# A change to a kernel

A Trainium2 kernel in Tile. Each change is traced through the code before it is run; then its result is given, and at the end why.

## The inputs

From the reference program:

~~~python
D_MODEL = 1024
BATCH = 1
SEQ = 512
DEPTH = 2
CTX_LEN = 256
GRID_W = 64
EPS = 1e-6
N_MOD = 9
D_FF = 2816
FNET_GROUPS = 4
FNET_GROUP_DIM = 128
FNET_DIM = FNET_GROUPS * FNET_GROUP_DIM
NA_HEADS = 8
NA_HEAD_DIM = 64
NA_DIM = NA_HEADS * NA_HEAD_DIM
NA_KH = 8
NA_KW = 16
AB_IN_DIM = FNET_DIM + 3 * NA_DIM
AB_OUT_DIM = FNET_DIM + NA_DIM
MLA_HEADS = 8
MLA_NOPE = 128
MLA_ROPE = 64
MLA_V = 128
MLA_Q_RANK = 384
MLA_KV_RANK = 128
MLA_IN_DIM = MLA_Q_RANK + MLA_KV_RANK + MLA_ROPE
ROPE_BASE = 10000.0
Q_BLOCK = 128
N_EVEN = (DEPTH + 1) // 2
N_ODD = DEPTH // 2
kernel_name = "hybrid_fnet_natten_mla_macaron_dit"
_drawn_inputs = setup_inputs
def setup_inputs(seed: int = 0) -> dict:
    key = jax.random.key(seed)
    ks = jax.random.split(key, 24)
    f32 = jnp.float32
    def nrm(k, shape, std):
        return jax.random.normal(k, shape, f32) * std
    return {
        "x": nrm(ks[0], (BATCH, SEQ, D_MODEL), 1.0),
        "c": nrm(ks[1], (BATCH, D_MODEL), 1.0),
        "ctx": nrm(ks[2], (BATCH, CTX_LEN, D_MODEL), 1.0),
        "c_ctx": nrm(ks[3], (D_MODEL,), 1.0),
        "ada_w": nrm(ks[4], (DEPTH, D_MODEL, N_MOD * D_MODEL), 0.5 * D_MODEL ** -0.5),
        "ada_b": nrm(ks[5], (DEPTH, N_MOD * D_MODEL), 0.02),
        "norm_g": 1.0 + nrm(ks[6], (DEPTH, 3, D_MODEL), 0.02),
        "ffn_w_gate": nrm(ks[7], (DEPTH, 2, D_MODEL, D_FF), D_MODEL ** -0.5),
        "ffn_w_up": nrm(ks[8], (DEPTH, 2, D_MODEL, D_FF), D_MODEL ** -0.5),
        "ffn_w_down": nrm(ks[9], (DEPTH, 2, D_FF, D_MODEL), D_FF ** -0.5),
        "ab_w_in": nrm(ks[10], (N_EVEN, D_MODEL, AB_IN_DIM), D_MODEL ** -0.5),
        "ab_rpb": nrm(ks[11], (N_EVEN, NA_HEADS, 2 * NA_KH - 1, 2 * NA_KW - 1), 0.1),
        "ab_w_out": nrm(ks[12], (N_EVEN, AB_OUT_DIM, D_MODEL), AB_OUT_DIM ** -0.5),
        "mla_w_in": nrm(ks[13], (N_ODD, D_MODEL, MLA_IN_DIM), D_MODEL ** -0.5),
        "mla_g_q": 1.0 + nrm(ks[14], (N_ODD, MLA_Q_RANK), 0.02),
        "mla_g_kv": 1.0 + nrm(ks[15], (N_ODD, MLA_KV_RANK), 0.02),
        "mla_w_uq": nrm(ks[16], (N_ODD, MLA_Q_RANK, MLA_HEADS * (MLA_NOPE + MLA_ROPE)), MLA_Q_RANK ** -0.5),
        "mla_w_uk": nrm(ks[17], (N_ODD, MLA_KV_RANK, MLA_HEADS * MLA_NOPE), MLA_KV_RANK ** -0.5),
        "mla_w_uv": nrm(ks[18], (N_ODD, MLA_KV_RANK, MLA_HEADS * MLA_V), MLA_KV_RANK ** -0.5),
        "mla_w_o": nrm(ks[19], (N_ODD, MLA_HEADS * MLA_V, D_MODEL), (MLA_HEADS * MLA_V) ** -0.5),
        "final_g": 1.0 + nrm(ks[20], (D_MODEL,), 0.02),
    }
def setup_inputs(seed=0):
    import zlib
    import numpy as np
    out = dict(_drawn_inputs(seed))
    spreads = {}
    factors = {'ctx': 2.76,
     'norm_g': 8.0,
     'ab_rpb': 8.0,
     'mla_g_q': 8.0,
     'mla_g_kv': 8.0,
     'final_g': 2.956}
    for name, (base, spread) in spreads.items():
        noise = np.random.default_rng([zlib.crc32(name.encode()), seed]).standard_normal(out[name].shape)
        drawn = base * np.exp(spread * noise) if base else spread * noise
        out[name] = __import__('jax').numpy.asarray(drawn.astype(out[name].dtype))
    for name, factor in factors.items():
        out[name] = (out[name] * factor).astype(out[name].dtype)
    return out
~~~

## The kernel

This version passes the check below. Parts that the changes do not touch are left out, as marked.

~~~python
from contextlib import ExitStack, contextmanager
import numpy as np
import concourse.bass as bass
import concourse.tile as tile
from concourse import mybir
from concourse.masks import make_identity
F32 = mybir.dt.float32
F32R = mybir.dt.float32r
AF = mybir.ActivationFunctionType
ALU = mybir.AluOpType
AX = mybir.AxisListType
P = 128
D = 1024
KD = D // P
SEQ = 512
CTX = 256
T = SEQ + CTX
FF = 2816
NF = FF // P
EPS = 1e-6
NEG = -1e30
LAT = (0, SEQ, 0)
CTXG = (SEQ, CTX, 1)
BOTH = (LAT, CTXG)
HALVES = ((0, 256, 0), (256, 256, 0))
NH = 260
NC = 130
def _program(tc, A, stages=None):
    nc = tc.nc
    es = ExitStack()
    PS = bass.MemoryType.PSUM
# ... lines 32 to 39 stand in the diff
    @contextmanager
    def psum_scope(**tags):
        with ExitStack() as st:
            old = dict(psum)
            for tag, bufs in tags.items():
                psum[tag] = pool("ps_" + tag, bufs, st, space=PS)
            yield
            psum.clear()
            psum.update(old)
    def bgt():
        return psum["bg"].tile([P, 1024], F32, name="bg")
    def smt(tag="sm"):
        return psum[tag].tile([P, 512], F32, name=tag)
    ident = const.tile([P, P], F32, name="ident")
    make_identity(nc, ident)
    ones = const.tile([P, P], F32, name="ones")
    nc.vector.memset(ones, 1.0)
    eps = const.tile([P, 1], F32, name="eps")
    nc.vector.memset(eps, EPS)
    def cload(name, shape):
        t = const.tile(shape, F32, name="c_" + name)
        nc.scalar.dma_start(t, A[name])
        return t
    cond = cload("cond", [P, KD, 2])
    adab = cload("ada_b", [P, 2, 9 * KD, 2])
    ng = cload("norm_g", [P, 6, KD, 2])
    fg = cload("final_g", [P, KD])
    gq = cload("mla_g_q", [P, 3])
# ... lines 68 to 78 stand in the diff
        nc.scalar.copy(onesel[:, v, :, v:v + 1], ones[:, 0:4].rearrange("p (a b) -> p a b", b=1))
    xk = []
    for k in range(KD):
        xk.append(const.tile([P, T], F32, name=f"x{k}"))
    def xload(k, g):
        sl = slice(g[0], g[0] + g[1])
        nc.sync.dma_start(xk[k][:, sl], A["xT"][k][:, sl])
    mod = [[const.tile([P, KD, 2], F32, name=f"mod{l}_{m}") for m in range(9)] for l in range(2)]
    amul = [[const.tile([P, KD, 2], F32, name=f"am{l}_{j}") for j in range(3)] for l in range(2)]
# ... lines 88 to 101 stand in the diff
            nc.vector.scalar_tensor_tensor(amul[l][j], mod[l][m], 1.0, ng[:, 3 * l + j],
# ... lines 103 to 156 stand in the diff
        for i, s in enumerate(srcs):
            if i == 0:
                nc.scalar.activation(acc[:, :n], s, AF.Square)
            else:
                sq = np_.tile([P, 512], F32, name="sq", bufs=2)
                nc.scalar.activation(sq[:, :n], s, AF.Square)
                adder.tensor_tensor(acc[:, :n], acc[:, :n], sq[:, :n], op=ALU.add)
        nt = n // P
        pst = smt(tag)
        for i in range(nt):
            nc.tensor.matmul(pst[:, i:i + 1], acc[:, i * P:(i + 1) * P], ones[:, 0:1], start=True, stop=True)
        st = tiny.tile([P, 12], F32, name="st")
        v, r, y = st[:, 0:nt], st[:, 4:4 + nt], st[:, 8:8 + nt]
        nc.vector.tensor_scalar(v, pst[:, 0:nt], 1.0 / dim, EPS, op0=ALU.mult, op1=ALU.add)
        nc.scalar.activation(r, pst[:, 0:nt], AF.Sqrt, scale=1.0 / dim, bias=eps)
        nc.vector.reciprocal(r, r)
        nc.vector.tensor_tensor(y, r, r, op=ALU.mult)
        nc.vector.tensor_tensor(y, y, v, op=ALU.mult)
        nc.vector.tensor_scalar(y, y, -0.5, 1.5, op0=ALU.mult, op1=ALU.add)
        nc.vector.tensor_tensor(r, r, y, op=ALU.mult)
        dg = np_.tile([P, 512], F32, name="dg", bufs=1)
        for i in range(nt):
            nc.vector.tensor_scalar(dg[:, i * P:(i + 1) * P], ident, st[:, 4 + i:5 + i], None, op0=ALU.mult)
        pb = smt(tag)
        nc.tensor.matmul(pb[:, :n], ones, dg[:, :n], start=True, stop=True)
        return pb
    def norm(l, j, groups, hh, hl, np_):
        a = amul[l][j]
        sh = mod[l][3 * j]
        def one(t0, n, v, tag):
            with tc.high_priority(offset=400):
                pb = rms_rows([xk[k][:, t0:t0 + n] for k in range(KD)], n, D, np_, nc.gpsimd, tag)
            for k in range(KD):
                s = slice(t0, t0 + n)
                tmp = np_.tile([P, 512], F32, name="tmp", bufs=2)
                nc.vector.scalar_tensor_tensor(tmp[:, :n], xk[k][:, s], a[:, k, v:v + 1], pb[:, :n],
                                               op0=ALU.mult, op1=ALU.mult)
                hi, lo = hx(hh, k, t0, n), hx(hl, k, t0, n)
                nc.scalar.activation(hi, tmp[:, :n], AF.Identity, bias=sh[:, k, v:v + 1])
                nc.vector.scalar_tensor_tensor(lo, tmp[:, :n], sh[:, k, v:v + 1], hi.bitcast(F32),
# ... lines 197 to 206 stand in the diff
            order = [(k, groups[0], b) for k in range(KD) for b in both]
            order += [(k, g, b) for g in groups[1:] for b in both for k in range(KD)]
# ... lines 209 to 226 stand in the diff
    def hpool(stack):
        hp = [pool(f"hp{g}", 1, stack) for g in range(2)]
        out = []
        for z in "hl":
            out.append([[hp[g].tile([P, n], F32R, name=f"h{z}{g}{k}") for k in range(KD)]
                        for g, n in enumerate((SEQ, CTX))])
# ... lines 233 to 304 stand in the diff
        st = ExitStack()
        ap = pool("ap", 4, st, side="right")
        vst = ExitStack()
        a_acts = []
        with ExitStack() as s1:
            np_ = pool("np", 1, s1)
            hh, hl = hpool(s1)
            norm(0, 1, BOTH, hh, hl, np_)
            with ExitStack() as s2:
                tb = pool("tb", 1, s2)
                ft = pool("ft", 1, s2)
                qp = pool("qp", 1, s2)
                cdh = tb.tile([P, 256], F32R, name="cdh")
                cdl = tb.tile([P, 256], F32R, name="cdl")
                cnh = tb.tile([P, 4, 2, NH], F32R, name="cnh")
# ... lines 320 to 336 stand in the diff
                    proj(p, w, hh, hl, BOTH, group_major)
                    return p
                def qk(c, which, pq=None):
                    if pq is None:
                        pq, = project([4 + 4 * which + c])
                    qh = qp.tile([P, T], F32R, name="qh")
                    ql = qp.tile([P, T], F32R, name="ql")
                    if which == 0:
                        nc.scalar.activation(qh, pq[:, :T], AF.Copy, scale=0.125)
                        nc.vector.scalar_tensor_tensor(ql, pq[:, :T], 0.125, qh.bitcast(F32),
                                                       op0=ALU.mult, op1=ALU.subtract)
                        for i, t in enumerate((qh, ql)):
# ... lines 349 to 356 left out
                def fourier(pu):
# ... lines 358 to 360 left out
                    ah = ap.tile([P, T], F32R, name="ah")
                    al = ap.tile([P, T], F32R, name="al")
                    for (base, nt, ch, cl, m, half) in ((0, 4, cnh, cnl, NH, 260), (SEQ, 2, cch, ccl, NC, 129)):
# ... lines 364 to 374 left out
                        for z in (1, 0):
                            for tt in range(nt):
                                cs = slice(tt * 256 + z * P, tt * 256 + (z + 1) * P)
# ... lines 378 to 382 left out
                        a32 = np_.tile([P, 512], F32, name="sq", bufs=2)
# ... lines 384 to 387 left out
                    a_acts.append((ah, al))
                for g in range(4):
                    pq = None
                    if g == 0:
                        pu, pq = project([0, 4], True)
                        tables()
                    else:
                        pu, = project([g])
                    fourier(pu)
                    qk(g, 0, pq)
                    qk(g, 1)
            vp = pool("vp", 1, vst, side="right")
            V = vp.tile([P, 6, 8, P], F32R, name="V")
            for half in range(2):
                wv = [wload(A["ab_v"][half, kk]) for kk in range(2)]
                for tp2 in range(3):
                    pv = smt()
# ... lines 405 to 414 stand in the diff
                        hs = slice(4 * half, 4 * half + 4)
                        split(V[:, tt, hs, 0:64], V[:, tt, hs, 64:128], src)
        return st, ap, a_acts, vst, V, dq, dk
    def na(state):
        st, ap, a_acts, vst, V, dq, dk = state
        gate = mod[0][5]
        with ExitStack() as s3:
            kp = pool("kp", 3, s3)
            np2 = pool("np2", 3, s3)
            pp = pool("pp", 2, s3)
            op = pool("op", 1, s3)
            lo_h, hi_h = slice(0, 64), slice(64, 128)
            def stacks(c, e):
                hs = slice(64 * e, 64 * e + 64)
# ... lines 429 to 536 left out
                ah = ap.tile([P, T], F32R, name="ah")
                al = ap.tile([P, T], F32R, name="al")
# ... lines 539 to 559 left out
    def mla():
        gate = mod[1][5]
        scale = 192.0 ** -0.5
        lo_h, hi_h = slice(0, 64), slice(64, 128)
        with ExitStack() as st:
# ... lines 565 to 586 left out
            with ExitStack() as s1:
# ... lines 588 to 601 left out
                pb = rms_rows(zq, SEQ, 384, np_, nc.gpsimd)
# ... lines 603 to 609 left out
                pr, = zproj([4], BOTH)
                zr = zp.tile([P, T], F32, name="zr")
                nc.scalar.copy(zr, pr[:, :T])
                for (t0, n, v) in BOTH:
                    s = slice(t0, t0 + n)
                    pb = rms_rows([kv32[:, s]], n, 128, np_)
                    nc.vector.scalar_tensor_tensor(kv32[:, s], kv32[:, s], gkv[:, 0:1], pb[:, :n],
                                                   op0=ALU.mult, op1=ALU.mult)
                split(kvh, kvl, kv32)
                kr32 = zp.tile([P, SEQ], F32, name="kr32")
                rope(kr32, zr[:, 0:SEQ], zp)
                split(krh[:, 0:SEQ], krl[:, 0:SEQ], kr32)
                split(krh[:, SEQ:T], krl[:, SEQ:T], zr[:, SEQ:T])
                ptk = bgt()
                for i in range(6):
                    nc.tensor.transpose(ptk[:, i * P:(i + 1) * P], kv32[:, i * P:(i + 1) * P], ident)
                split(cth.rearrange("p a b -> p (a b)"), ctl.rearrange("p a b -> p (a b)"), ptk[:, :T])
            qa = pool("qa", 1, st)
            bp = pool("bp", 2, st)
            up = pool("up", 2, st)
            qall = []
# ... lines 631 to 644 stand in the diff
                    for e in range(2):
                        es_ = slice(e * 512, (e + 1) * 512)
# ... lines 647 to 654 stand in the diff
                    rope(r32, zr_, qp)
                    qre = qa.tile([P, SEQ], F32R, name=f"qre{c}")
                    qro = qa.tile([P, SEQ], F32R, name=f"qro{c}")
                    nc.scalar.copy(qre[lo_h], r32[lo_h])
                    nc.scalar.copy(qro[hi_h], r32[hi_h])
                    nc.vector.tensor_tensor(qre[hi_h], r32[lo_h], qre[lo_h].bitcast(F32), op=ALU.subtract)
                    nc.vector.tensor_tensor(qro[lo_h], r32[hi_h], qro[hi_h].bitcast(F32), op=ALU.subtract)
# ... lines 662 to 671 stand in the diff
                    queries(c)
# ... lines 673 to 683 stand in the diff
                    qr = hi_h if e else lo_h
                    qs = qro if e else qre
                    ah = ap.tile([P, SEQ], F32R, name="ah")
                    al = ap.tile([P, SEQ], F32R, name="al")
                    for hb in range(2):
                        pTh = pp.tile([P, 6, 256], F32R, name="pTh")
                        pTl = pp.tile([P, 6, 256], F32R, name="pTl")
                        for b2 in range(2):
                            b = 2 * hb + b2
                            bs = slice(b * P, (b + 1) * P)
                            b2s = slice(b2 * P, (b2 + 1) * P)
                            qc = slice(e * 512 + b * P, e * 512 + (b + 1) * P)
                            ps = bgt()
                            for (t0, n, v) in BOTH:
                                s = slice(t0, t0 + n)
                                o = ps[:, s]
# ... lines 700 to 728 left out
                        cs = slice(e * P, (e + 1) * P)
# ... lines 730 to 734 left out
            for c in range(4):
                acts = attend(c)
                wts = [wload(A["mla_o"][2 * c + i]) for i in range(2)]
                if c < 3:
                    down(acts, wts, gate, (LAT,))
                else:
                    for hv in HALVES:
                        down(acts, wts, gate, (hv,))
    def final():
        with ExitStack() as st:
            np_ = pool("np", 1, st)
            fp = pool("fp", 4, st)
            for (t0, n, v) in HALVES:
                sl = slice(t0, t0 + n)
                pb = rms_rows([xk[k][:, sl] for k in range(KD)], n, D, np_, nc.gpsimd, "sm" if t0 else "nr")
                for k in range(KD):
                    o = fp.tile([P, 512], F32, name="o")
                    nc.vector.scalar_tensor_tensor(o[:, :n], xk[k][:, sl], fg[:, k:k + 1], pb[:, :n],
                                                   op0=ALU.mult, op1=ALU.mult)
                    nc.sync.dma_start(A["out"][k][:, sl], o[:, :n])
    if stages and stages[0] != "f0":
# ... lines 756 to 762 stand in the diff
                    for m in range(9):
                        for _ in gemv(l, m, gp):
                            pass
    todo = stages or ("f0", "m0", "f1", "f2", "m1", "f3")
# ... lines 767 to 773 stand in the diff
        with psum_scope(sm=2, ss=3, tps=2, po=1):
# ... lines 775 to 783 stand in the diff
            ffn(1, 1, (LAT,), HALVES)
        final()
    es.close()
def _perm(a):
    return a.reshape(8, 64, -1).transpose(1, 0, 2).reshape(512, -1)
def _tables():
    t = {}
    d = np.arange(128, dtype=np.float64)
    ang = 2 * np.pi * ((d[:, None] * d[None]) % 128) / 128
    t["t_cd"] = np.concatenate([np.cos(ang), np.sin(ang)], 1).astype(np.float32)
    tp = np.arange(512)
# ... lines 795 to 801 stand in the diff
    t["t_cc"] = cc.reshape(2, 128, 2 * NC).transpose(1, 0, 2).reshape(128, 4 * NC).astype(np.float32)
    half = 32
    inv = np.float32(10000.0) ** (-np.arange(0, half, 2, dtype=np.float32) / np.float32(half))
    row = (nat // 64).astype(np.float32)
    col = (nat % 64).astype(np.float32)
    ar = (row[:, None] * inv[None]).astype(np.float32)
    ac = (col[:, None] * inv[None]).astype(np.float32)
    ang = np.concatenate([ar, ar, ac, ac], 1).astype(np.float64)
    sgn = np.concatenate([-np.ones(16), np.ones(16), -np.ones(16), np.ones(16)])
    cos = np.cos(ang).T.astype(np.float32)
    sin = (np.sin(ang) * sgn).T.astype(np.float32)
# ... lines 813 to 815 left out
def _na_bias(rpb):
    out = np.full((8, 128, 2, 256), NEG, np.float32)
# ... lines 818 to 837 left out
def _layout(i):
    A = {}
# ... lines 840 to 872 left out
def kernel(**inputs):
# ... lines 874 to 877 left out
    A = {n: nc.dram_tensor("in_" + n, a.shape, F32, kind="ExternalInput").ap() for n, a in arrays.items()}
    A["out"] = nc.dram_tensor("out", (KD, P, SEQ), F32, kind="ExternalOutput").ap()
# ... lines 880 to 884 left out
~~~

## The check

Each version is built for the chip and then run in the instruction-level simulator with its race detector on. The run must end, and the outputs must be finite and agree with the reference within bounds. A version can fail by a data race, a semaphore race, a deadlock, NaN or inf, wrong values, a read of memory that it has not written, or a refusal by the build. The simulator fills memory that was never written with NaN and refuses most reads of bytes that still belong to an earlier tile. Tile gives a tile its slot at its first write; tiles of one tag take their slots in the order in which the code first writes them, while other ready work may be reordered; a deadlock over slots is found when the kernel is built.

## Change 1, to the kernel above

~~~diff
--- before.py
+++ after.py
@@ -32,8 +32,8 @@
     def pool(name, bufs, stack=es, **kw):
         return stack.enter_context(tc.tile_pool(name=name, bufs=bufs, **kw))
     const = pool("const", 1)
-    w32p = pool("w32p", 3)
-    wp = pool("wp", 4)
+    w32p = pool("w32p", 6)
+    wp = pool("wp", 8)
     dram = pool("dram", 1, space=bass.MemoryType.DRAM)
     tiny = pool("tiny", 6)
     psum = {}
@@ -68,11 +68,13 @@
     gkv = cload("mla_g_kv", [P, 1])
     sc = const.tile([P, KD, 2], F32, name="sc")
     nc.scalar.activation(sc, cond, AF.Silu)
-    sel = const.tile([P, KD, 4, 32], F32R, name="sel")
-    nc.vector.memset(sel.bitcast(F32), 0.0)
-    for q in range(4):
-        nc.scalar.copy(sel[:, :, q, 0:2], sc)
-        nc.vector.tensor_tensor(sel[:, :, q, 2:4], sc, sel[:, :, q, 0:2].bitcast(F32), op=ALU.subtract)
+    def make_sel(p):
+        sel = p.tile([P, KD, 4, 32], F32R, name="sel")
+        nc.vector.memset(sel.bitcast(F32), 0.0)
+        for q in range(4):
+            nc.scalar.copy(sel[:, :, q, 0:2], sc)
+            nc.vector.tensor_tensor(sel[:, :, q, 2:4], sc, sel[:, :, q, 0:2].bitcast(F32), op=ALU.subtract)
+        return sel
     onesel = const.tile([P, 2, 4, 32], F32R, name="onesel")
     nc.vector.memset(onesel.bitcast(F32), 0.0)
     for v in range(2):
@@ -88,14 +90,26 @@
     def split(hi, lo, src, eng=None):
         nc.scalar.copy(hi, src)
         (eng or nc.vector).tensor_tensor(lo, src, hi.bitcast(F32), op=ALU.subtract)
-    def wload(src, cols=1024, pool=None, ring=None):
-        pool = pool or wp
-        w = (ring or w32p).tile([P, 1024], F32, name="w32")
-        nc.sync.dma_start(w[:, :cols], src)
-        hi = pool.tile([P, 1024], F32R, name="whi", bufs=None if pool is wp else 2)
-        lo = pool.tile([P, 1024], F32R, name="wlo", bufs=None if pool is wp else 2)
-        split(hi[:, :cols], lo[:, :cols], w[:, :cols])
+    def wsplit(src, cols=512):
+        hi = wp.tile([P, 512], F32R, name="whi")
+        lo = wp.tile([P, 512], F32R, name="wlo")
+        split(hi[:, :cols], lo[:, :cols], src)
         return hi, lo
+    def wraw(src, ring=None):
+        w = (ring or w32p).tile([P, 512], F32, name="w32")
+        w = w[:, :src.shape[-1]]
+        nc.sync.dma_start(w, src)
+        return w
+    def wload(src, ring=None):
+        cols = src.shape[-1]
+        out = []
+        for c in range(0, cols, 512):
+            n = min(512, cols - c)
+            out.append(wsplit(wraw(src[:, c:c + n], ring), n))
+        return out
+    def wcols(w, c0, n=P):
+        t, o = divmod(c0, 512)
+        return [z[:, o:o + n] for z in w[t]]
     def mod_done(l, m):
         j, kind = divmod(m, 3)
         if kind == 1:
@@ -103,54 +117,73 @@
                                            op0=ALU.add, op1=ALU.mult)
         if kind == 2 and j != 1:
             nc.vector.tensor_scalar(mod[l][m], mod[l][m], 0.5, None, op0=ALU.mult)
-    def mod_spread(l, m, ps, ncol, tpool):
-        t = tpool.tile([P, 1024], F32, name="gt", bufs=1)
+    def mod_spread(l, m, ps, ncol, tpool, half=None):
+        cols = 1024 if half is None else 512
+        k0 = 4 * (half or 0)
+        ks = slice(k0, k0 + cols // P)
+        t = tpool.tile([P, cols], F32, name="gt", bufs=1)
         nc.vector.transpose(t, ps)
         tv = t.rearrange("p (n q j) -> p n q j", q=4, j=32)
         for q in range(4):
             r = slice(32 * q, 32 * q + 32)
-            o = mod[l][m][r]
-            nc.vector.tensor_tensor(o, tv[r, :, q, 0:2], adab[r, l, m * KD:(m + 1) * KD, :], op=ALU.add)
+            o = mod[l][m][r, ks]
+            nc.vector.tensor_tensor(o, tv[r, :, q, 0:2], adab[r, l, m * KD + ks.start:m * KD + ks.stop, :],
+                                    op=ALU.add)
             if ncol == 4:
                 nc.vector.tensor_tensor(o, o, tv[r, :, q, 2:4], op=ALU.add)
-        mod_done(l, m)
-    def gemv_first(tpool, ring):
+        if half != 0:
+            mod_done(l, m)
+    def gemv_first(sel, tpool, ring):
         for m in (1, 0):
             ps = bgt()
             for k in range(KD):
-                wh, wl = wload(A["ada_w"][0, k * P:(k + 1) * P, m * D:(m + 1) * D], ring=ring)
+                w = wload(A["ada_w"][0, k * P:(k + 1) * P, m * D:(m + 1) * D], ring=ring)
                 xload(k, LAT if m == 1 else CTXG)
                 st_ = sel[:, k].rearrange("p a b -> p (a b)")
                 for half in range(2):
                     c = slice(half * 512, (half + 1) * 512)
-                    nc.tensor.matmul(ps[:, c], st_, wh[:, c], start=(k == 0), stop=False)
-                    nc.tensor.matmul(ps[:, c], st_, wl[:, c], start=False, stop=(k == KD - 1))
+                    nc.tensor.matmul(ps[:, c], st_, w[half][0], start=(k == 0), stop=False)
+                    nc.tensor.matmul(ps[:, c], st_, w[half][1], start=False, stop=(k == KD - 1))
             mod_spread(0, m, ps, 4, tpool)
+    def graw(src, p):
+        w = p.tile([P, 512], F32, name="gw", bufs=2)
+        nc.sync.dma_start(w, src)
+        return w
     def gemv(l, m, acc_pool):
-        acc = [acc_pool.tile([P, 1024], F32, name=f"gacc{v}", bufs=1) for v in range(2)]
-        for k in range(KD):
-            w = w32p.tile([P, 1024], F32, name="w32")
-            nc.sync.dma_start(w, A["ada_w"][l, k * P:(k + 1) * P, m * D:(m + 1) * D])
+        for half in range(2):
+            cols = slice(m * D + half * 512, m * D + (half + 1) * 512)
+            acc = [acc_pool.tile([P, 512], F32, name=f"gacc{v}", bufs=1) for v in range(2)]
+            for k in range(KD):
+                w = graw(A["ada_w"][l, k * P:(k + 1) * P, cols], acc_pool)
+                for v in range(2):
+                    if k == 0:
+                        nc.vector.tensor_scalar(acc[v], w, sc[:, k, v:v + 1], None, op0=ALU.mult)
+                    else:
+                        nc.vector.scalar_tensor_tensor(acc[v], w, sc[:, k, v:v + 1], acc[v],
+                                                       op0=ALU.mult, op1=ALU.add)
+                if k < KD - 1:
+                    yield
+            ps = smt("nr")
             for v in range(2):
-                if k == 0:
-                    nc.vector.tensor_scalar(acc[v], w, sc[:, k, v:v + 1], None, op0=ALU.mult)
-                else:
-                    nc.vector.scalar_tensor_tensor(acc[v], w, sc[:, k, v:v + 1], acc[v],
-                                                   op0=ALU.mult, op1=ALU.add)
-            if k < KD - 1:
-                yield
-        ps = bgt()
-        for v in range(2):
-            hi = wp.tile([P, 1024], F32R, name="whi")
-            lo = wp.tile([P, 1024], F32R, name="wlo")
-            split(hi, lo, acc[v])
-            st_ = onesel[:, v].rearrange("p a b -> p (a b)")
-            for half in range(2):
-                c = slice(half * 512, (half + 1) * 512)
-                nc.tensor.matmul(ps[:, c], st_, hi[:, c], start=(v == 0), stop=False)
-                nc.tensor.matmul(ps[:, c], st_, lo[:, c], start=False, stop=(v == 1))
-        mod_spread(l, m, ps, 2, acc_pool)
-        yield
+                hi, lo = wsplit(acc[v])
+                st_ = onesel[:, v].rearrange("p a b -> p (a b)")
+                nc.tensor.matmul(ps, st_, hi, start=(v == 0), stop=False)
+                nc.tensor.matmul(ps, st_, lo, start=False, stop=(v == 1))
+            mod_spread(l, m, ps, 2, acc_pool, half)
+            yield
+    def gemv_pe(l, m, acc_pool, sel):
+        for half in range(2):
+            cols = slice(m * D + half * 512, m * D + (half + 1) * 512)
+            ps = smt("nr")
+            for k in range(KD):
+                hi, lo = wsplit(graw(A["ada_w"][l, k * P:(k + 1) * P, cols], acc_pool))
+                st_ = sel[:, k].rearrange("p a b -> p (a b)")
+                nc.tensor.matmul(ps, st_, hi, start=(k == 0), stop=False)
+                nc.tensor.matmul(ps, st_, lo, start=False, stop=(k == KD - 1))
+                if k < KD - 1:
+                    yield
+            mod_spread(l, m, ps, 4, acc_pool, half)
+            yield
     def rms_rows(srcs, n, dim, np_, adder=None, tag="sm"):
         adder = adder or nc.vector
         acc = np_.tile([P, 512], F32, name="acc", bufs=2)
@@ -197,10 +230,10 @@
                                                op0=ALU.add, op1=ALU.subtract)
         for i, (t0, n, v) in enumerate(groups):
             one(t0, n, v, "sm" if i else "nr")
-    def mm3(out, whi, wlo, xhi, xlo, first=True, last=True):
-        nc.tensor.matmul(out, whi, xhi, start=first, stop=False)
-        nc.tensor.matmul(out, whi, xlo, start=False, stop=False)
-        nc.tensor.matmul(out, wlo, xhi, start=False, stop=last)
+    def mm3(out, whi, wlo, xhi, xlo, first=True, last=True, more=False):
+        nc.tensor.matmul(out, whi, xhi, start=first, stop=False, skip_group_check=more)
+        nc.tensor.matmul(out, whi, xlo, start=False, stop=False, skip_group_check=more)
+        nc.tensor.matmul(out, wlo, xhi, start=False, stop=last, skip_group_check=more)
     def proj(outs, wts, hh, hl, groups, group_major=False):
         both = list(zip(outs, wts))
         if group_major:
@@ -209,18 +242,16 @@
         else:
             order = [(k, g, b) for k in range(KD) for g in groups for b in both]
         for k, (t0, n, v), (ps, w) in order:
-            c = slice(k * P, (k + 1) * P)
-            mm3(ps[:, t0:t0 + n], w[0][:, c], w[1][:, c], hx(hh, k, t0, n), hx(hl, k, t0, n),
+            mm3(ps[:, t0:t0 + n], *wcols(w, k * P), hx(hh, k, t0, n), hx(hl, k, t0, n),
                 k == 0, k == KD - 1)
-    def down(acts, wts, gate, groups):
+    def down(acts, wts, gate, groups, ds=range(KD)):
         na = len(acts)
-        for d in range(KD):
-            c = slice(d * P, (d + 1) * P)
+        for d in ds:
             pd = [smt() for _ in groups]
             for p, (t0, n, v) in zip(pd, groups):
                 s = slice(t0, t0 + n)
                 for i in range(na):
-                    mm3(p[:, :n], wts[i][0][:, c], wts[i][1][:, c], acts[i][0][:, s], acts[i][1][:, s],
+                    mm3(p[:, :n], *wcols(wts[i], d * P), acts[i][0][:, s], acts[i][1][:, s],
                         i == 0, i == na - 1)
                 nc.vector.scalar_tensor_tensor(xk[d][:, s], p[:, :n], gate[:, d, v:v + 1], xk[d][:, s],
                                                op0=ALU.mult, op1=ALU.add)
@@ -233,72 +264,206 @@
         return out
     def hx(h, k, t0, n):
         return h[0][k][:, t0:t0 + n] if t0 < SEQ else h[1][k][:, t0 - SEQ:t0 - SEQ + n]
+    def wnorm(l, j, groups, nh, hp, cp, np_):
+        a = amul[l][j]
+        sh = mod[l][3 * j]
+        B = {nm: ([hp.tile([P, nh], F32R, name=f"{nm}h{k}") for k in range(4)], [None] * 4)
+             for nm in ("B11", "B21", "B22", "T1", "T2", "T3", "T4")}
+        raw = {}
+        def stage(name, k, kk, c0, c1, t0, v, pb, o=0):
+            if (name, k) not in raw:
+                raw[name, k] = (cp.tile([P, nh], F32, name="c") if name == "B21" else
+                                hp.tile([P, nh], F32, name=f"r{name}{k}"))
+            dst = raw[name, k][:, o:o + c1 - c0]
+            nc.vector.scalar_tensor_tensor(dst, xk[kk][:, c0:c1], a[:, kk, v:v + 1], pb[:, c0 - t0:c1 - t0],
+                                           op0=ALU.mult, op1=ALU.mult)
+            nc.scalar.activation(dst, dst, AF.Identity, bias=sh[:, kk, v:v + 1])
+        def block(name, k, src, home=None):
+            tag = f"r{home}{k}" if home else f"{name}l{k}"
+            B[name][1][k] = hp.tile([P, nh], F32R, name=f"{name}l{k}", tag=tag)
+            split(B[name][0][k], B[name][1][k], raw[src, k])
+        def sub(eng, k, dst, x, y):
+            eng.tensor_tensor(raw[dst, k], raw[x, k], raw[y, k], op=ALU.subtract)
+        def rms(t0, n, v, tag):
+            with tc.high_priority(offset=400):
+                return rms_rows([xk[k][:, t0:t0 + n] for k in range(KD)], n, D, np_, nc.gpsimd, tag)
+        (t0, n, v), (t1, n1, v1) = groups
+        pb = rms(t0, n, v, "nr")
+        for h, nm in enumerate(("B11", "B21")):
+            for k in range(4):
+                stage(nm, k, 4 * h + k, 0, nh, 0, v, pb)
+                block(nm, k, nm)
+        if n > nh:
+            for h, nm in enumerate(("B12", "B22")):
+                for k in range(4):
+                    stage(nm, k, 4 * h + k, nh, n, 0, v, pb)
+        pb = rms(t1, n1, v1, "sm")
+        for k in range(4):
+            stage("B12", k, k, t1, t1 + n1, t1, v1, pb, t1 - nh)
+            stage("B22", k, 4 + k, t1, t1 + n1, t1, v1, pb, t1 - nh)
+            block("B22", k, "B22")
+            sub(nc.vector, k, "B11", "B12", "B11")
+            sub(nc.gpsimd, k, "B12", "B22", "B12")
+            sub(nc.vector, k, "B22", "B22", "B11")
+            block("T1", k, "B11")
+        for k in range(4):
+            sub(nc.gpsimd, k, "B21", "B21", "B22")
+        for k in range(4):
+            block("T2", k, "B22", "B11")
+        for k in range(4):
+            block("T3", k, "B12", "B22")
+        for k in range(4):
+            block("T4", k, "B21", "B12")
+        return B
     def ffn(l, s, groups, parts, mods=(), first=False):
+        n_all = sum(g[1] for g in groups)
+        nh = n_all // 2
+        np2 = NF // 2
+        wi = 2 * l + s
+        gate = mod[l][6 * s + 2]
+        halves = (slice(0, nh), slice(nh, 2 * nh))
         with ExitStack() as st:
-            ap = pool("ap", 4, st, side="right")
-            np_ = pool("np", 1, st)
-            hh, hl = hpool(st)
             if first:
                 with ExitStack() as s0:
-                    gemv_first(pool("g0", 1, s0), pool("ring", 7, s0))
-            gp = pool("gp", 1, st)
-            tp = pool("tp", 2, st)
-            wx = pool("wx", 1, st)
-            norm(l, 2 * s, parts, hh, hl, np_)
-            wi = 2 * l + s
-            gate = mod[l][6 * s + 2]
+                    gemv_first(make_sel(pool("selp", 1, s0)), pool("g0", 1, s0), pool("ring", 14, s0))
+            ap = pool("ap", 4, st, side="right")
+            hp = pool("hp", 1, st)
+            sp = pool("sp", 2, st)
+            cp = pool("cp", 8, st)
+            with ExitStack() as s0:
+                B = wnorm(l, 2 * s, parts, nh, hp, cp, pool("np", 1, s0, side="right"))
+            gs = ExitStack()
+            if first:
+                sel = make_sel(pool("selp", 1, gs, side="right"))
+            gp = [pool("gp", 1, gs, side="right")]
             acts = {}
             def steps():
+                if first:
+                    yield from gemv_pe(l, 2, gp[0], sel)
+                    gs.close()
+                    gp[0] = pool("gp", 1, gs, side="right")
                 for (l_, m_) in mods:
-                    yield from gemv(l_, m_, gp)
+                    yield from gemv(l_, m_, gp[0])
             pump = steps()
-            n_step = -(-len(mods) * KD // (NF - 5))
-            def act(i, pg, pu, grps):
-                if i not in acts:
-                    acts[i] = (ap.tile([P, T], F32R, name="ah"), ap.tile([P, T], F32R, name="al"))
-                ah, al = acts[i]
-                t0 = grps[0][0]
-                n = sum(g[1] for g in grps)
-                sl = slice(t0, t0 + n)
-                sg = tp.tile([P, T], F32, name="sg")
-                nc.scalar.activation(sg[:, :n], pg[:, sl], AF.Silu)
-                a32 = tp.tile([P, T], F32, name="a32", bufs=1)
-                nc.vector.tensor_tensor(a32[:, :n], sg[:, :n], pu[:, sl], op=ALU.mult)
-                split(ah[:, sl], al[:, sl], a32[:, :n])
-            def gu(i, g, u, grps):
-                pg = bgt()
-                pu = bgt()
-                if i == 0:
-                    proj((pg, pu), (g, u), hh, hl, parts, True)
-                else:
-                    proj((pg,), (g,), hh, hl, grps)
-                    proj((pu,), (u,), hh, hl, grps)
-                act(i, pg, pu, grps)
-            def dw(i):
-                return wload(A["ffn_d"][wi, i])
-            e1, e2 = NF - 2, NF - 1
-            for i in range(NF - 1):
-                g = wload(A["ffn_gu"][wi, 0, i])
-                u = wload(A["ffn_gu"][wi, 1, i])
-                gu(i, g, u, groups if i < e1 else parts[:1])
-                if i > 2:
-                    for _ in range(n_step if i > 3 or not first else KD):
-                        next(pump, None)
-                if i % 2 == 1 and i >= 3:
-                    pr = (i - 3, i - 2)
-                    down([acts.pop(f) for f in pr], [dw(f) for f in pr], gate, groups)
-            w1 = (g, u)
-            w2 = (wload(A["ffn_gu"][wi, 0, e2], pool=wx), wload(A["ffn_gu"][wi, 1, e2], pool=wx))
-            gu(e2, *w2, parts[:1])
+            total = 2 * KD * (len(mods) + first)
+            rate = total / (14.0 * (np2 - 2))
+            done = [0.0]
+            def tick(n=1.0):
+                if 1 not in acts:
+                    return
+                done[0] += n * rate
+                while done[0] >= 1:
+                    next(pump, None)
+                    done[0] -= 1
+            class Mat:
+                def __init__(self, kind, j, mate=None):
+                    self.kind, self.j, self.mate = kind, j, mate
+                    a11, a12 = self.load(0)
+                    self.src = {1: a11, 2: a12, 3: a12, 6: a11}
+                    self.xy = bgt()
+                    self.X, self.Y = self.xy[:, 0:nh], self.xy[:, 512:512 + nh]
+                    self.c, self.val, self.did = {}, {}, set()
+                def load(self, i):
+                    src = A["ffn_gu"][wi, self.kind, 2 * self.j + i]
+                    return [wraw(src[:, t * 512:(t + 1) * 512]) for t in range(2)]
+                def sums(self):
+                    a21, a22 = self.load(1)
+                    s1 = sp.tile([P, 512], F32, name="s")
+                    nc.gpsimd.tensor_tensor(s1, a21, a22, op=ALU.add)
+                    nc.gpsimd.tensor_tensor(a21, self.src[1], a21, op=ALU.subtract)
+                    self.src.update({4: a22, 5: s1, 7: a21})
+                def ctile(self):
+                    return cp.tile([P, nh], F32, name="c")
+                def product(self, p):
+                    if p == 5:
+                        self.sums()
+                    w = [wsplit(self.src[p])]
+                    if p == 5:
+                        nc.gpsimd.tensor_tensor(self.src[6], self.src[5], self.src[6], op=ALU.subtract)
+                    if {2, 5} <= self.did | {p} and p in (2, 5):
+                        nc.gpsimd.tensor_tensor(self.src[3], self.src[3], self.src[6], op=ALU.subtract)
+                    if p == 2:
+                        self.Z = smt()[:, 0:nh]
+                    out = {1: self.X, 5: self.Y, 2: self.Z if p == 2 else None, 6: self.X, 3: self.Y,
+                           7: self.X, 4: self.X}[p]
+                    hh, hl = B[{1: "B11", 2: "B21", 3: "B22", 4: "T4", 5: "T1", 6: "T2", 7: "T3"}[p]]
+                    for k in range(4):
+                        mm3(out, *wcols(w, k * P), hh[k], hl[k], k == 0 and p in (1, 2, 5), k == 3, p in (3, 4, 6, 7))
+                    self.did.add(p)
+                    if p in (1, 5, 6):
+                        self.c[p] = self.ctile()
+                        nc.scalar.copy(self.c[p], out)
+                    if p == 2:
+                        self.combine(0, 1, self.Z)
+                    if p in (3, 6) and {3, 6} <= self.did:
+                        self.combine(1, 6, self.Y)
+                    if p == 7:
+                        self.combine(3, 5, self.X)
+                    if p == 4:
+                        self.ready(2, self.X)
+                    tick()
+                def combine(self, q, p, ps):
+                    nc.vector.tensor_tensor(self.c[p], ps, self.c[p], op=ALU.add)
+                    self.ready(q, self.c[p])
+                def ready(self, q, v):
+                    if self.kind == 0:
+                        g = v if q != 2 else self.ctile()
+                        nc.scalar.activation(g, v, AF.Silu)
+                        self.val[q] = g
+                        return
+                    i = 2 * self.j + q // 2
+                    if i not in acts:
+                        acts[i] = (ap.tile([P, T], F32R, name="ah"), ap.tile([P, T], F32R, name="al"))
+                    ah, al = [t[:, halves[q % 2]] for t in acts[i]]
+                    a32 = self.mate.val[q]
+                    nc.vector.tensor_tensor(a32, a32, v, op=ALU.mult)
+                    split(ah, al, a32)
+            def dw(j):
+                out = [[], []]
+                for t in range(2):
+                    for e in range(2):
+                        out[e].append(wsplit(wraw(A["ffn_d"][wi, 2 * j + e][:, t * 512:(t + 1) * 512])))
+                return out
+            def pair(j):
+                return [acts[2 * j], acts[2 * j + 1]]
+            def D_(j):
+                down(pair(j), dw(j), gate, groups)
+                del acts[2 * j], acts[2 * j + 1]
+            g = Mat(0, 0)
+            u = Mat(1, 0, g)
+            for ps in ((1, 2), (5, 6, 3), (7,), (4,)):
+                for m in (g, u):
+                    for p in ps:
+                        m.product(p)
+            prev = None
+            for j in range(1, np2):
+                g = Mat(0, j)
+                g.product(1)
+                if prev:
+                    prev.product(4)
+                g.product(5)
+                for p in (2, 6, 3, 7):
+                    g.product(p)
+                u = Mat(1, j, g)
+                u.product(1)
+                g.product(4)
+                if first and j == 2:
+                    D_(0)
+                if j < np2 - 1 and not (first and j == 1):
+                    D_(j - 1)
+                for p in (5, 2, 6, 3, 7):
+                    u.product(p)
+                prev = u
             for _ in pump:
                 pass
-            pr = (e1 - 2, e1 - 1)
-            down([acts.pop(f) for f in pr], [dw(f) for f in pr], gate, groups)
-            dws = [dw(e1), dw(e2)]
-            down([acts[e1], acts[e2]], dws, gate, parts[:1])
-            gu(e1, *w1, parts[1:])
-            gu(e2, *w2, parts[1:])
-            down([acts[e1], acts[e2]], dws, gate, parts[1:])
+            gs.close()
+            ws = dw(np2 - 2)
+            down(pair(np2 - 2), ws, gate, parts[:1], range(0, 4))
+            u.product(4)
+            down(pair(np2 - 2), ws, gate, parts[:1], range(4, 8))
+            ws2 = dw(np2 - 1)
+            down(pair(np2 - 1), ws2, gate, parts[:1])
+            down(pair(np2 - 2) + pair(np2 - 1), ws + ws2, gate, parts[1:])
     def fnet():
         dq = [[dram.tile([P, T], F32, name=f"dq{c}_{i}") for i in range(2)] for c in range(4)]
         dk = [[dram.tile([P, T], F32, name=f"dk{c}_{i}") for i in range(2)] for c in range(4)]
@@ -320,17 +485,15 @@
                 cnl = tb.tile([P, 4, 2, NH], F32R, name="cnl")
                 cch = tb.tile([P, 2, 2, NC], F32R, name="cch")
                 ccl = tb.tile([P, 2, 2, NC], F32R, name="ccl")
-                def tload(hi, lo, src, cols):
-                    w = w32p.tile([P, 1024], F32, name="w32")
-                    nc.sync.dma_start(w[:, :cols], src)
-                    split(hi, lo, w[:, :cols], nc.gpsimd)
+                def tload(hi, lo, src):
+                    cols = src.shape[-1]
+                    for c in range(0, cols, 416):
+                        z = slice(c, min(c + 416, cols))
+                        split(hi[:, z], lo[:, z], wraw(src[:, z]), nc.gpsimd)
                 def tables():
-                    tload(cdh, cdl, A["t_cd"], 256)
-                    for tt in range(4):
-                        tload(cnh[:, tt].rearrange("p a b -> p (a b)"),
-                              cnl[:, tt].rearrange("p a b -> p (a b)"), A["t_cn"][tt], 2 * NH)
-                    tload(cch.rearrange("p t a b -> p (t a b)"), ccl.rearrange("p t a b -> p (t a b)"),
-                          A["t_cc"], 4 * NC)
+                    tload(cdh, cdl, A["t_cd"])
+                    tload(cnh.rearrange("p t a b -> p (t a b)"), cnl.rearrange("p t a b -> p (t a b)"), A["t_cn"])
+                    tload(cch.rearrange("p t a b -> p (t a b)"), ccl.rearrange("p t a b -> p (t a b)"), A["t_cc"])
                 def project(cs, group_major=False):
                     w = [wload(A["ab_in"][c]) for c in cs]
                     p = [bgt() for _ in cs]
@@ -405,10 +568,8 @@
                     for e in range(2):
                         tt = 2 * tp2 + e
                         for k in range(KD):
-                            wh, wl = wv[k // 4]
-                            cs = slice((k % 4) * 256, (k % 4 + 1) * 256)
                             mm3(pv[:, e * 256:(e + 1) * 256], hx(hh, k, tt * P, P), hx(hl, k, tt * P, P),
-                                wh[:, cs], wl[:, cs], k == 0, k == KD - 1)
+                                *wcols(wv[k // 4], (k % 4) * 256, 256), k == 0, k == KD - 1)
                     for e in range(2):
                         tt = 2 * tp2 + e
                         src = pv[:, e * 256:(e + 1) * 256].rearrange("p (h d) -> p h d", d=64)
@@ -631,14 +792,13 @@
             with ExitStack() as s2:
                 qp = pool("qp", 1, s2)
                 def queries(c):
-                    wk = wload(A["mla_ukv"][c][:, 0:256], 256)
-                    wn = wload(A["mla_uqn"][c], 768)
-                    wr_ = wload(A["mla_uqr"][c], 384)
+                    wk = wload(A["mla_ukv"][c][:, 0:256])
+                    wn = wload(A["mla_uqn"][c])
+                    wr_ = wload(A["mla_uqr"][c])
                     pq = bgt()
                     for e in range(2):
                         for k in range(3):
-                            cs = slice(k * 256 + e * P, k * 256 + (e + 1) * P)
-                            mm3(pq[:, e * 512:(e + 1) * 512], wn[0][:, cs], wn[1][:, cs], cqh[k], cql[k],
+                            mm3(pq[:, e * 512:(e + 1) * 512], *wcols(wn, k * 256 + e * P), cqh[k], cql[k],
                                 k == 0, k == 2)
                     qnh = qp.tile([P, 1024], F32R, name="qnh")
                     qnl = qp.tile([P, 1024], F32R, name="qnl")
@@ -647,8 +807,7 @@
                         split(qnh[:, es_], qnl[:, es_], pq[:, es_])
                     pr_ = smt()
                     for k in range(3):
-                        cs = slice(k * P, (k + 1) * P)
-                        mm3(pr_, wr_[0][:, cs], wr_[1][:, cs], cqh[k], cql[k], k == 0, k == 2)
+                        mm3(pr_, *wcols(wr_, k * P), cqh[k], cql[k], k == 0, k == 2)
                     zr_ = qp.tile([P, SEQ], F32, name="zr_")
                     nc.scalar.copy(zr_, pr_)
                     r32 = qp.tile([P, SEQ], F32, name="r32")
@@ -662,10 +821,9 @@
                     qph = qa.tile([P, 1024], F32R, name=f"qph{c}")
                     qpl = qa.tile([P, 1024], F32R, name=f"qpl{c}")
                     for e in range(2):
-                        cs = slice(e * P, (e + 1) * P)
                         es_ = slice(e * 512, (e + 1) * 512)
                         pqp = smt()
-                        mm3(pqp, wk[0][:, cs], wk[1][:, cs], qnh[:, es_], qnl[:, es_])
+                        mm3(pqp, *wcols(wk, e * P), qnh[:, es_], qnl[:, es_])
                         split(qph[:, es_], qpl[:, es_], pqp)
                     qall.append((qph, qpl, qre, qro))
                 for c in range(4):
@@ -673,11 +831,10 @@
             sq_.close()
             pp = pool("pp", 2, st)
             def attend(c):
-                w = w32p.tile([P, 1024], F32, name="w32")
-                nc.sync.dma_start(w[:, :256], A["mla_ukv"][c][:, 256:512])
+                w = wraw(A["mla_ukv"][c][:, 256:512])
                 uvh = up.tile([P, 256], F32R, name="uvh")
                 uvl = up.tile([P, 256], F32R, name="uvl")
-                split(uvh, uvl, w[:, :256])
+                split(uvh, uvl, w)
                 qph, qpl, qre, qro = qall[c]
                 out = []
                 for e in range(2):
@@ -756,7 +913,7 @@
         for k in range(KD):
             xload(k, LAT)
             xload(k, CTXG)
-        with ExitStack() as st, psum_scope(bg=2):
+        with ExitStack() as st, psum_scope(nr=2):
             gp = pool("gp", 1, st)
             for l in range(2):
                 if any(x in stages for x in (("m0", "f1"), ("f2", "m1", "f3"))[l]):
@@ -767,7 +924,7 @@
     main = dict(bg=2, sm=3, nr=1)
     with psum_scope(**main):
         if "f0" in todo:
-            ffn(0, 0, BOTH, BOTH, [(0, m) for m in range(2, 9)], first=True)
+            ffn(0, 0, BOTH, BOTH, [(0, m) for m in range(3, 9)], first=True)
         if "m0" in todo:
             state = fnet()
     if "m0" in todo:
@@ -775,9 +932,9 @@
             na(state)
     with psum_scope(**main):
         if "f1" in todo:
-            ffn(0, 1, BOTH, BOTH, [(1, m) for m in range(9)])
+            ffn(0, 1, BOTH, BOTH, [(1, m) for m in range(5)])
         if "f2" in todo:
-            ffn(1, 0, BOTH, BOTH)
+            ffn(1, 0, BOTH, BOTH, [(1, m) for m in range(5, 9)])
         if "m1" in todo:
             mla()
         if "f3" in todo:
@@ -795,7 +952,7 @@
     nat = (tp % 8) * 64 + tp // 8
     ang = 2 * np.pi * ((nat[:, None] * nat[None, :NH]) % 512) / 512
     cn = np.stack([np.cos(ang), np.sin(ang)], 1) / 256.0
-    t["t_cn"] = cn.reshape(4, 128, 2 * NH).astype(np.float32)
+    t["t_cn"] = cn.reshape(4, 128, 2 * NH).transpose(1, 0, 2).reshape(128, 8 * NH).astype(np.float32)
     n = np.arange(256)
     ang = 2 * np.pi * ((n[:, None] * np.arange(NC)[None]) % 256) / 256
     cc = np.stack([np.cos(ang), np.sin(ang)], 1) / np.sqrt(256.0 * 128.0)
~~~

### Trace

1. Hunks in order.
- Pools: `w32p` 3→6, `wp` 4→8 slots, tiles now [P,512] (2 KiB per partition).
- `sel` moves into `make_sel(p)`.
- `wload` split into `wraw`, `wsplit`, `wcols`; tags `w32`, `whi`, `wlo`.
- `mod_spread` by halves; `gemv` uses `gw`, `gacc`, PSUM `nr`; new `gemv_pe`.
- `mm3` gains `skip_group_check`; `proj`, `down` use `wcols`; `down` gains `ds`.
- `wnorm`: blocks B11..T4 in `hp`, raw B21 in `cp` tag `c` (8 slots).
- `ffn`: seven-product scheme, `Mat`, PSUM `bg` (2), `sm` (3), pools `ap`, `sp`, `cp`, `gp`.
- `fnet`, `mla`: 512-wide weight pieces, `tload` in 416 columns, `t_cn` relaid.
- Schedule of `mods` moved.

2. Algebra of `wnorm`. `sub` gives rB11=B12−B11 (T1), rB12=B22−B12 (T3), rB22=B22−T1 (T2), rB21=B21−T2 ("T4"). `block("B22")` is split before rB22 is overwritten. With S1=a21+a22, S3=a11−a21, S2=S1−a11, S4=a12−S2: q0=P1+P2; X=P1+P6, c6 copies it; Y=P5+P3, q1=Y+c6; X+=P7, q3=X+c5; X+=a22·(B21−T2), q2. These are C11, C12, C22, C21. `i = 2*j + q//2`, half `q % 2` match. For `parts=HALVES`, nh=256, `n > nh` is false and the second group fills offset `t1 - nh`=0. For BOTH, nh=384, columns 384:512 fill 0:128 and context fills 128:384. Every column is written.

3. In-place order. `src[6]` is a11: the subtract into a21 reads a11 in `sums`, before `src[6]` is overwritten at p=5. `src[3]` (a12) is overwritten only once both 2 and 5 have been split. In order 1,5,2 S2 exists at p=2; in order 1,2,5 it is written one line earlier. Both orders give S4.

4. Tag reuse in `hp`. `T2l` takes tag `rB11k`, whose last reader is `block("T1")`; `T3l` takes `rB22k`, last read by the B21 subtract and T2; `T4l` takes `rB12k`, last read by T3. Each reader is written earlier in the code, so each slot frees.

5. PSUM flags. X is bank 0 and Y bank 1 of `xy`, Z its own bank. `start` is set for p=1,2,5 at k=0 only. The Trainium skill, "PSUM — Partial Sum Buffer", states that a first matmul clears bits only over its own bank and that a synchronised read in mid-group is allowed. p=5's start touches Y alone, so X's bits survive for 6,7,4. `combine` has one PSUM input.

6. `bg` slots, 2. Writes: g_j at `g.product(1)`, needing g_{j−1}, freed at its product 4. u_j needs u_{j−1}, freed at `prev.product(4)`, earlier. No cycle there.

7. `w32` slots, 6. `a11, a12` first, then a21, a22 at p=5. a11 lives to p6, a12 to p3, a21 to p7, a22 to p4.
- j=0: g11,g12,u11,u12 (4); g5 adds 2 (6); g6, g3 free two; u5 takes them. Fits.
- j≥1: u_{j−1}.a22 (from j=2 on), g11, g12 (3; 2 at j=1); prev4 frees; g5 (4); after g7 only g22.
`gemv` now uses its own `gw` tag. The peak is 6.

8. `whi`/`wlo`, 8. Products hold one each. At the tail `ws` (4) and `ws2` (4) both live to the last `down`; `u.product(4)` takes a fifth slot between them and frees it before `ws2`. Total 8, exactly. In `fnet`, `project([0,4])` and `wv` hold 4; `queries` holds 1+2+1; `mla_o` holds 4. `zproj` is not printed.

9. `c` slots, 8. j=0: g holds c1,c6,c5, then g.val2; u.c1 is freed at q0 along with g.c1. Peak about 5. Steady: g_{j−1}.val2, g.c1, then c5, c6 (prev4 freed val2), u.c1, g.val2, u.c5 = 6; u2 frees two; u.c6. Raw B21 (4) are released by T4's split, which needs no `c` slot. Within 8.

10. `ah`/`al`, 4 each. acts[2j] first written at u.product(2), acts[2j+1] at u.product(7). Not first: `D_(j-1)` runs after `prev.product(4)`? At j=1, u0 finished all products before the loop, so D_(0) is sound. At j=2, `prev`=u1 completes before `D_(1)`. At j=10 no D: acts 18,19,20,21 live = 4. With `first`: j=1 skips, acts 0–3 live; j=2 runs D_(0), D_(1) before u2 writes 4. The count holds at 4.

11. Is `mod[0][2]` written before its read in `D_(0)`? total=16·7=112, rate=112/126=0.889. Ticks count once `1 in acts`: u7, g4, u4 of j=0 (3); j=1: g 6, u1, g4, u 5 (13), total 16; j=2 before D_(0): g1, prev4, five, u1, g4 (9), total 25. 25·0.889=22 steps; `gemv_pe` needs 16. The gate, halved by `mod_done` at half 1, precedes D_(0). In f1 the gate `mod[0][8]` comes from f0's drained pump; f2 needs mod[1][0..2], made in f1; `mla` needs 3..5, with 5 from f2.

12. Pool order on the right side: `ap`, then `np` closed, then `selp`, `gp`; `gs.close()` in the generator pops these two in stack order and reopens `gp`. `gt` [P,512] with `transpose(t, ps)` has matching shapes; `ks` covers 4 chunks.

13. `nr`, 1 slot. `gemv_pe` holds it over 8 steps; `rms` used it earlier in code. PSUM banks: 4+3+1=8. Z and `down` share `sm`; each is read soon after its write.

14. SBUF in f0, per partition. `w32p` 12288, `wp` 32768, `tiny` 576, `ap` 24576. `hp`: 28 hi + 12 lo (B11, B21, B22, T1 gives 16, correcting the count) + 12 raw = 56×1536=86016. `sp` 4096, `cp` 12288. `const`: xk 24576, ident+ones 1024, onesel 1024, adab 1152, ng 384, mod/amul 24×64=1536, small about 300: about 30000. Subtotal about 202600. During `wnorm`, `np`: acc 4096, sq 4096, dg 2048 = 10240, total about 212800. The Trainium skill, "SBUF — State Buffer", gives about 208 KiB usable. The margin is very thin; padding of small tiles decides it. `gp`: gacc 4096, gw 4096, gt 2048 = 10240, the same size; with `gemv_pe`, gw+gt 6144 plus `sel` 4096 = 10240 as well. All three phases sit at the same total, just under the limit.

15. Remaining operands. GpSimd subtracts touch SBUF only. `t_cn` is 2080 columns = 5×416; `t_cc` 520 = 416+104; even widths. `wcols(wv, 256·(k%4), 256)` stays inside one piece. `wn` offsets up to 640 fall in piece 1 of width 256. `skip_group_check` is accepted only if the builder knows it; no printed line decides that.

16. Precision: the sums are fp32 and split hi/lo, so cancellation in T2/T4 costs little against the bound, which is not printed.

17. Weighing. No certain fault was found. Possible ones, in order met: an SBUF refusal from the thin margin of step 14, then a slot deadlock at the exact counts 6, 8, 4. The riskiest new access is the early read of `mod[0][2]` in `D_(0)`, closed by `if first and j == 2`. The forecast is a pass.

Verdict before the run: it passes the check (chance of passing: 62 in 100).

### Result

The version passed the check.

## Why change 1 passed

A near version deadlocked:

~~~text
DeadlockException: Deadlock detected!
Tile w32_900 (needed by I-901, InstDMACopy from kernel.py::101) is waiting for a slot of tag 'w32' (without tag= or offset=, a tile's tag is its name) of pool 'w32p' (bufs=6); all of that tag's slots are held by w32_760, w32_762, w32_765, w32_767, w32_873, w32_875.
If the tiles on a line above must be live at the same time, raise bufs= for their tag or give some of them another tag.
  line 1032, in kernel: with tile.TileContext(nc) as tc:
~~~

From that version to this one:

~~~diff
--- before.py
+++ after.py
@@ -146,4 +146,8 @@
                     nc.tensor.matmul(ps[:, c], st_, w[half][1], start=False, stop=(k == KD - 1))
             mod_spread(0, m, ps, 4, tpool)
+    def graw(src, p):
+        w = p.tile([P, 512], F32, name="gw", bufs=2)
+        nc.sync.dma_start(w, src)
+        return w
     def gemv(l, m, acc_pool):
         for half in range(2):
@@ -151,5 +155,5 @@
             acc = [acc_pool.tile([P, 512], F32, name=f"gacc{v}", bufs=1) for v in range(2)]
             for k in range(KD):
-                w = wraw(A["ada_w"][l, k * P:(k + 1) * P, cols])
+                w = graw(A["ada_w"][l, k * P:(k + 1) * P, cols], acc_pool)
                 for v in range(2):
                     if k == 0:
@@ -173,5 +177,5 @@
             ps = smt("nr")
             for k in range(KD):
-                (hi, lo), = wload(A["ada_w"][l, k * P:(k + 1) * P, cols])
+                hi, lo = wsplit(graw(A["ada_w"][l, k * P:(k + 1) * P, cols], acc_pool))
                 st_ = sel[:, k].rearrange("p a b -> p (a b)")
                 nc.tensor.matmul(ps, st_, hi, start=(k == 0), stop=False)
@@ -346,4 +350,6 @@
             done = [0.0]
             def tick(n=1.0):
+                if 1 not in acts:
+                    return
                 done[0] += n * rate
                 while done[0] >= 1:
@@ -437,14 +443,13 @@
                     prev.product(4)
                 g.product(5)
-                g.product(2)
+                for p in (2, 6, 3, 7):
+                    g.product(p)
+                u = Mat(1, j, g)
+                u.product(1)
+                g.product(4)
                 if first and j == 2:
                     D_(0)
                 if j < np2 - 1 and not (first and j == 1):
                     D_(j - 1)
-                for p in (6, 3, 7):
-                    g.product(p)
-                u = Mat(1, j, g)
-                u.product(1)
-                g.product(4)
                 for p in (5, 2, 6, 3, 7):
                     u.product(p)
~~~

The tightest place is tag `w32` (`w32p`, 6 slots) in the first pair of `ffn`. The two `Mat` constructors load four tiles and `g.product(5)` loads a21 and a22: six live.

In the near version `gemv_pe` read its weights through `wload`, hence `wraw` and `w32p`, and `tick()` had no guard. With rate 112/126, the fifth tick, at the end of `g.product(5)`, pumps a step and asks for a seventh slot. The message fits: w32_760, 762, 765, 767 are likely the constructor loads, w32_873 and 875 the loads of `sums`, w32_900 the pumped load; it names no roles.

The rule comes from the check's description: tiles of one tag are first written in code order. The next `w32` release is g's a11, whose last reader is `wsplit` in `g.product(6)`. That `whi` tile comes after the pumped step's `whi`, which needs w32_900: a cycle.

The six loads also stand in the passing kernel. Two edits protect them. `graw` allocates `p.tile([P, 512], F32, name="gw", bufs=2)` in `gp`, so the pump takes no `w32` slot. `if 1 not in acts: return` holds back every tick of the first pair before that of `u.product(7)`, when only the two a22 tiles remain. Either edit alone is not run. The simulator pass settles nothing about the chip.

The trace in hindsight. Step 7 decided it: peak 6 of 6 with the pump on tag `gw`. Step 17 named the `mod[0][2]` read as riskiest; the near run points to `w32`.

Step 9 is false for j=0: "g holds c1,c6,c5" and "Peak about 5". `u.product(2)` frees g.c1 before c5 exists; the peak is 4 (c5 and c6 of g and u).

The counts in step 11 (25 ticks, 22 steps, 16 needed) recompute.

The result settles the SBUF margin, the exact slot counts 6, 8, 4, `skip_group_check` and the precision bound. Step 8 left out unprinted `zproj`; steps 14 to 16 rested on unprinted facts.

To carry over. When a generator is pumped between the steps of another loop, count each tag's live tiles at every pump point. If a tag is full there, check whether the release it waits for needs a tile of another tag that is written after the pumped step's.
